# Low weight halves built by ScalarE negation plus accumulating Pool DMA, all V heads split once from PSUM, and the head-group loops unrolled

A Trainium2 kernel in raw Bass, reviewed for correctness before it was run.

## The reference

~~~python
import jax, jax.numpy as jnp
from jax import lax
import numpy as np
D_MODEL = 1024
BATCH = 1
SEQ = 512
DEPTH = 1
HEAD_DIM = 64
N_Q_HEADS = D_MODEL // HEAD_DIM
N_KV_HEADS = N_Q_HEADS // 4
D_CONV = D_MODEL
CONV_WIDTH = 3
WINDOW = 128
BLOCK = 128
D_FF = ((8 * D_MODEL // 3 + 127) // 128) * 128
EPS = 1e-6
SPLITS = [D_CONV, D_CONV, D_CONV,
          N_Q_HEADS * HEAD_DIM, N_KV_HEADS * HEAD_DIM, N_KV_HEADS * HEAD_DIM,
          D_MODEL, D_MODEL]
D_IN = sum(SPLITS)
kernel_name = "hybrid_gated_conv_swa_encoder_block"
def rms_norm(x, gain):
    xf = x.astype(jnp.float32)
    y = xf * lax.rsqrt(jnp.mean(xf * xf, axis=-1, keepdims=True) + EPS)
    return (y * gain.astype(jnp.float32)).astype(x.dtype)
def dwconv3(x, w):
    ch = x.shape[-1]
    pad = (CONV_WIDTH - 1) // 2
    return lax.conv_general_dilated(
        x, w.astype(x.dtype)[:, None, :], window_strides=(1,),
        padding=((pad, pad),), dimension_numbers=("NWC", "WIO", "NWC"),
        feature_group_count=ch)
def alibi_slopes(n_heads):
    return jnp.asarray(2.0 ** (-8.0 * np.arange(1, n_heads + 1) / n_heads), dtype=jnp.float32)
def windowed_gqa(q, k, v, sink):
    b, s, _, hd = q.shape
    g = N_Q_HEADS // N_KV_HEADS
    nb = s // BLOCK
    qb = q.reshape(b, nb, BLOCK, N_KV_HEADS, g, hd)
    def band(t):
        tp = jnp.pad(t, ((0, 0), (BLOCK, BLOCK), (0, 0), (0, 0)))
        tp = tp.reshape(b, nb + 2, BLOCK, N_KV_HEADS, hd)
        return jnp.concatenate([tp[:, :-2], tp[:, 1:-1], tp[:, 2:]], axis=2)
    kb, vb = band(k), band(v)
    scores = jnp.einsum('bnqkgd,bnjkd->bkgnqj', qb, kb).astype(jnp.float32)
    scores = scores * (1.0 / np.sqrt(hd)).astype(np.float32)
    blk = jnp.arange(nb)[:, None]
    qpos = blk * BLOCK + jnp.arange(BLOCK)[None, :]
    kpos = (blk - 1) * BLOCK + jnp.arange(3 * BLOCK)[None, :]
    dist = jnp.abs(qpos[:, :, None] - kpos[:, None, :])
    valid = (dist <= WINDOW) & (kpos[:, None, :] >= 0) & (kpos[:, None, :] < s)
    slopes = alibi_slopes(N_Q_HEADS).reshape(N_KV_HEADS, g, 1, 1, 1)
    bias = -slopes * dist.astype(jnp.float32)[None, None]
    scores = jnp.where(valid[None, None], scores + bias[None], -1e30)
    sink_b = sink.astype(jnp.float32).reshape(1, N_KV_HEADS, g, 1, 1, 1)
    m = jnp.maximum(jnp.max(scores, axis=-1, keepdims=True), sink_b)
    p = jnp.exp(scores - m)
    p = p / (jnp.sum(p, axis=-1, keepdims=True) + jnp.exp(sink_b - m))
    out = jnp.einsum('bkgnqj,bnjkd->bnqkgd', p.astype(v.dtype), vb)
    return out.reshape(b, s, N_Q_HEADS * hd)
def token_mixer(h, w_in, conv_w, q_gain, k_gain, sink, w_o):
    b, s, _ = h.shape
    proj = h @ w_in
    cb, cc, cu, q, k, v, ga, gb = jnp.split(proj, np.cumsum(SPLITS)[:-1].tolist(), axis=-1)
    y_a = cb * dwconv3(cc * cu, conv_w)
    q = rms_norm(q.reshape(b, s, N_Q_HEADS, HEAD_DIM), q_gain)
    k = rms_norm(k.reshape(b, s, N_KV_HEADS, HEAD_DIM), k_gain)
    v = v.reshape(b, s, N_KV_HEADS, HEAD_DIM)
    y_b = windowed_gqa(q, k, v, sink)
    merged = jax.nn.sigmoid(ga) * y_a + jax.nn.sigmoid(gb) * y_b
    return merged @ w_o
def conv_ffn(h, w_up, ffn_conv_w, ffn_conv_b, w_down):
    a, gbr = jnp.split(h @ w_up, 2, axis=-1)
    a = dwconv3(a, ffn_conv_w) + ffn_conv_b
    return (jax.nn.gelu(a) * gbr) @ w_down
def setup_inputs(seed: int = 0) -> dict:
    key = jax.random.key(seed)
    ks = jax.random.split(key, 16)
    nrm = jax.random.normal
    f32 = jnp.float32
    L, D = DEPTH, D_MODEL
    return {
        "x": nrm(ks[0], (BATCH, SEQ, D), f32),
        "c": nrm(ks[1], (BATCH, D), f32),
        "w_ada": nrm(ks[2], (L, D, 6 * D), f32) * (0.5 * D ** -0.5),
        "b_ada": nrm(ks[3], (L, 6 * D), f32) * 0.01,
        "norm1_gain": 1.0 + 0.02 * nrm(ks[4], (L, D), f32),
        "w_in": nrm(ks[5], (L, D, D_IN), f32) * D ** -0.5,
        "conv_w": nrm(ks[6], (L, CONV_WIDTH, D_CONV), f32) * CONV_WIDTH ** -0.5,
        "q_gain": 1.0 + 0.02 * nrm(ks[7], (L, HEAD_DIM), f32),
        "k_gain": 1.0 + 0.02 * nrm(ks[8], (L, HEAD_DIM), f32),
        "sink": 0.5 * nrm(ks[9], (L, N_Q_HEADS), f32),
        "w_o": nrm(ks[10], (L, D, D), f32) * D ** -0.5,
        "norm2_gain": 1.0 + 0.02 * nrm(ks[11], (L, D), f32),
        "w_up": nrm(ks[12], (L, D, 2 * D_FF), f32) * D ** -0.5,
        "ffn_conv_w": nrm(ks[13], (L, CONV_WIDTH, D_FF), f32) * CONV_WIDTH ** -0.5,
        "ffn_conv_b": 0.01 * nrm(ks[14], (L, D_FF), f32),
        "w_down": nrm(ks[15], (L, D_FF, D), f32) * D_FF ** -0.5,
    }
def reference(x, c, w_ada, b_ada, norm1_gain, w_in, conv_w, q_gain, k_gain, sink,
              w_o, norm2_gain, w_up, ffn_conv_w, ffn_conv_b, w_down):
    c_act = jax.nn.silu(c)
    for l in range(DEPTH):
        mod = c_act @ w_ada[l] + b_ada[l]
        sh1, sc1, g1, sh2, sc2, g2 = [t[:, None, :] for t in jnp.split(mod, 6, axis=-1)]
        h = rms_norm(x, norm1_gain[l]) * (1.0 + sc1) + sh1
        x = x + g1 * token_mixer(h, w_in[l], conv_w[l], q_gain[l], k_gain[l], sink[l], w_o[l])
        h = rms_norm(x, norm2_gain[l]) * (1.0 + sc2) + sh2
        x = x + g2 * conv_ffn(h, w_up[l], ffn_conv_w[l], ffn_conv_b[l], w_down[l])
    return x
_drawn_inputs = setup_inputs
def setup_inputs(seed=0):
    import zlib
    import numpy as np
    out = dict(_drawn_inputs(seed))
    spreads = {}
    factors = {'b_ada': 4.606,
     'norm1_gain': 7.692,
     'q_gain': 200.0,
     'k_gain': 200.0,
     'sink': 8.0,
     'norm2_gain': 64.0,
     'ffn_conv_b': 200.0}
    for name, (base, spread) in spreads.items():
        noise = np.random.default_rng([zlib.crc32(name.encode()), seed]).standard_normal(out[name].shape)
        drawn = base * np.exp(spread * noise) if base else spread * noise
        out[name] = __import__('jax').numpy.asarray(drawn.astype(out[name].dtype))
    for name, factor in factors.items():
        out[name] = (out[name] * factor).astype(out[name].dtype)
    return out
~~~

## The kernel before

This version passed the check below.

Parts that the change does not touch are left out, as marked.

~~~python
import concourse.bass as bass
from concourse import mybir
from contextlib import ExitStack
import numpy as np
class Tally:
    def __init__(self, eng, sem):
        self.eng, self.sem, self.n, self.turn = eng, sem, 0, 0
    def enter(self, i, per):
        self.start, self.per, self.turn = self.n, per, i * per
    def leave(self, turns):
        assert self.n - self.start == self.per, (self.n - self.start, self.per)
        self.n, self.turn = self.start + turns * self.per, 0
    def inc(self, ins):
        ins.then_inc(self.sem, 1)
        self.n += 1
    def link(self, ins):
        self.inc(ins)
        self.eng.wait_ge(self.sem, self.turn + self.n)
def encoder_block(nc, x, c, w_ada, b_ada, norm1_gain, w_in, conv_w, q_gain, k_gain, sink, w_o,
                  norm2_gain, w_up, ffn_conv_w, ffn_conv_b, w_down, out):
    fp32, f32r = mybir.dt.float32, mybir.dt.float32r
    ALU, ACT, AX = mybir.AluOpType, mybir.ActivationFunctionType, mybir.AxisListType
    MUL, ADD, SUB, MAX = ALU.mult, ALU.add, ALU.subtract, ALU.max
    P = 128
    S, D = x.shape[1], x.shape[2]
    KT = D // P
    NB = S // P
    HD = q_gain.shape[1]
    H = D // HD
    KV = H // 4
    HG = H // KV
    FF = w_down.shape[1]
    FT = FF // P
    PC = 2 * P
    EPS = 1e-6
    BAND = 3 * P
    MASKED = -1e35
    GELU_C, GELU_S = 0.044715, float(np.sqrt(2 / np.pi))
    RS = 1.0 / np.sqrt(HD)
    COL_B, COL_C, COL_U, COL_Q = 0, D, 2 * D, 3 * D
    COL_K = 4 * D
    COL_V = COL_K + KV * HD
    COL_GA = COL_V + KV * HD
    COL_GB = COL_GA + D
    MIX = [COL_Q, COL_C, COL_U, COL_B, COL_GA, COL_GB]
    NM = len(MIX)
    P_MIX = 2
    P_WO = P_MIX + NM * KV
    P_UP = P_WO + D // PC
    P_DOWN = P_UP + 2 * (FF // PC)
    CH = [8, 8, FT - 16]
    P_END = P_DOWN + len(CH) * (D // PC)
    PA_C, PA_B, PA_G1, PA_G2, PA_CW = 0, KT, 7 * KT, 8 * KT, 9 * KT
    PA_QG, PA_KG = 12 * KT, 12 * KT + 1
    ROWS1 = 12 * KT + 2
    PA_FW, PA_FB = ROWS1, ROWS1 + 3 * FT
    ROWS2 = 4 * FT
    HT = KT // 2
    RING = 8
    PE_ADA = [KT]
    DVE_ADA = [n for n in range(2 * KT) if n not in PE_ADA]
# ... lines 62 to 67 left out
    with ctx:
        def sb(name, shape, dt=fp32, into=ctx):
            return into.enter_context(nc.sbuf_tensor(name, shape, dt))
        def sem(name):
            return ctx.enter_context(nc.semaphore(name))
# ... lines 73 to 97 left out
        acc0 = sb("acc0", [P, 2, 2, D // 2], into=start)
        c_b = sb("c_b", [P, P], into=start)
        start.close()
        mixer = ExitStack()
        merged = sb("merged", [P, KT, S], into=mixer)
        k_st = sb("k_st", [P, 2, KV, S], f32r, into=mixer)
        v_nat = sb("v_nat", [P, NB, KV * HD], into=mixer)
        q_st = sb("q_st", [P, HG, S], f32r, into=mixer)
        v_st = sb("v_st", [P, NB, 2, HD], f32r, into=mixer)
        bias = sb("bias", [P, HG, BAND], into=mixer)
        prob = sb("prob", [P, 2, HG, BAND], into=mixer)
        pt_hi = sb("pt_hi", [P, 2, HG * P], f32r, into=mixer)
        pt_lo = sb("pt_lo", [P, 2, HG * P], f32r, into=mixer)
        ada = sb("ada", [P, 2, D], into=mixer)
        acc = sb("acc", [P, D], into=mixer)
# ... lines 113 to 123 left out
        bank = [ctx.enter_context(nc.psum_tensor(f"bank{i}", [P, S], fp32)) for i in range(8)]
        SC, TB, OB, MB = (2, 3), (4, 5), 6, 7
# ... lines 126 to 130 left out
        w_in_slot = [sem(f"w_loaded{s}") for s in range(2)]
        out_dma = [sem(f"out_stored{s}") for s in range(2)]
        const_done = sem("const_done")
        dist_done = sem("dist_done")
        bias_done = sem("bias_done")
        hi_ready = sem("hi_ready")
        lo_ready = sem("lo_ready")
        units_done = sem("units_done")
        par_t, par_c = sem("par_transposed"), sem("par_copied")
        c_t, c_th = sem("c_transposed"), sem("c_tanh")
        x_sq = sem("x_squared")
        xd_done, xr_done = sem("x_diag"), sem("x_rstd_spread")
        r_copy, xr_pool = sem("x_rstd_copied"), sem("x_normed_by_pool")
# ... lines 144 to 150 left out
        g_act, g_dve = sem("drained_by_act"), sem("drained_by_dve")
        score_free, t_free, o_free, m_free = sem("score_free"), sem("t_free"), sem("o_free"), sem("m_free")
        mix_free = sem("mix_free")
        q_sq, q_hi, q_lo = sem("q_squared"), sem("q_high"), sem("q_low")
        ssq_done, s_done, t_done, pt_h, pv_done = (sem("q_sums"), sem("scores"), sem("p_transposed"),
                                                   sem("pt_high"), sem("pv"))
        v_staged, shift_ready, exp_done, p_ready = sem("v_staged"), sem("shift_ready"), sem("exp_done"), sem("p_ready")
        ma_done = sem("branch_a_gated")
        out_low = sem("outputs_of_low_values")
        m_hi_pool = sem("merged_high_by_pool")
        m_hi, m_lo, m_lo_dve = sem("merged_high"), sem("merged_low"), sem("merged_low_last")
        x2_done, x2_sq, sum_done, ss_done, diag_done, r_done = (sem("x2"), sem("x2_squared"), sem("x2_summed"),
                                                                sem("norm2_sums"), sem("diag"), sem("rstd_spread"))
# ... lines 164 to 169 left out
        ffn_tiles = sem("ffn_tiles")
        yt_done = sem("y_transposed")
        act_done, dve_done, pool_done = sem("act_steps"), sem("dve_steps"), sem("pool_steps")
        HS = S // 2
        WO_BANK = [2, 3, 0, 1, 4, 5]
        WO_HALVES = [(0, 6, 6), (0, 7, 7), (1, 6, 4), (1, 7, 5)]
        def half(c):
            return slice(c * HS, (c + 1) * HS)
        def wo_parts(k):
            if k < HT:
                return k_st[:, 0, k, :], k_st[:, 1, k, :]
            return h_hi[:, k, :], h_lo[:, k, :]
        def by_pool(m):
# ... lines 183 to 187 left out
        def tb(f):
            return (a_buf, b_buf)[f % 4 // 2][:, f % 2, :]
        def at(i, per, n):
            return n if i is None else i * per + n
        TS = [[0, 1], [2, 3, 4], [5, 6, 7], [8, 9]]
        NT = 10
        STEPS, STEPS_UP = 36, 8
        block = ctx.enter_context(nc.Block())
        @block.sync
        def _(sp):
            def load(i, per, n, src):
                if n >= 2:
                    sp.wait_ge(lo_ready, at(i, 2 * per, 2 * n - 2))
                sp.dma_start(w_raw[:, n % 2, 0:src.shape[1], :], src).then_inc(w_in_slot[n % 2], 16)
            def parameters():
                rows = KT
                for src, n in ((b_ada, 6 * KT), (norm1_gain, KT), (norm2_gain, KT), (conv_w[0], 3 * KT)):
                    sp.dma_start(par_rows[rows:rows + n, 0:P],
                                 src.rearrange("a (f p) -> (a f) p", p=P)).then_inc(par_in, 16)
                    rows += n
                for r, src in enumerate((q_gain, k_gain)):
                    for a in range(2):
                        sp.dma_start(par_rows[rows + r:rows + r + 1, a * HD:(a + 1) * HD], src).then_inc(par_in, 16)
                sp.dma_start(par_rows[0:3 * FT, P:2 * P],
                             ffn_conv_w[0].rearrange("a (f p) -> (a f) p", p=P)).then_inc(par_in, 16)
                sp.dma_start(par_rows[3 * FT:4 * FT, P:2 * P],
                             ffn_conv_b.rearrange("a (f p) -> (a f) p", p=P)).then_inc(par_in, 16)
                sp.dma_start(sink_b[:, :], sink.to_broadcast([P, H])).then_inc(sink_in, 16)
            sp.dma_start(par_rows[0:KT, 0:P], c.rearrange("a (f p) -> (a f) p", p=P)).then_inc(c_in, 16)
            for b in range(NB):
                sp.dma_start(x_nat[:, b, :], x[0, b * P:(b + 1) * P, :]).then_inc(x_in[b], 16)
            for n in range(2 * KT):
                a, k = n // KT, n % KT
                m = n - RING
                if m in PE_ADA:
                    sp.wait_ge(pe_ada, PE_ADA.index(m) + 1)
                elif m >= 0:
                    sp.wait_ge(gemv_done, DVE_ADA.index(m) + 1)
                sp.dma_start(ada0[:, n % RING],
                             w_ada[0, k * P:(k + 1) * P, 0:2 * D].rearrange("p (s n) -> p s n", s=2)[
                                 :, :, a * (D // 2):(a + 1) * (D // 2)]).then_inc(ada0_in[n % RING], 16)
                if n == 3:
                    parameters()
                if n == 7:
                    load(None, 0, 0, wi[:, :, COL_K:COL_K + PC])
                if n == 9:
                    sp.wait_ge(par_t, 2)
                    load(None, 0, 1, wi[:, :, COL_V:COL_V + PC])
            with sp.Fori(1, KV + 1) as g1:
                g = g1 - 1
                for n in range(NM):
                    load(g, NM, P_MIX + n, wi[:, :, bass.ds(g1 * PC + (MIX[n] - PC), PC)])
                    for k in ([], [], [0, 1, 2, 3], [4, 5], [6, 7], [])[n]:
                        sp.wait_ge(gemv_done, g * KT + (G0 + k - 1))
                        sp.dma_start(ada[:, k % 2, :],
                                     w_ada[0, k * P:(k + 1) * P, bass.ds(g1 * D + D, D)]).then_inc(ada_in[k % 2], 16)
            for n in range(D // PC):
                load(None, 0, P_WO + n, wo[:, :, n * PC:(n + 1) * PC])
# ... lines 246 to 254 left out
        @block.gpsimd
        def _(pool):
            steps = Tally(pool, pool_done)
            def low(i, per, n, units=(0, 1)):
                for u in units:
                    pool.wait_ge(hi_ready, at(i, 2 * per, 2 * n + u + 1))
                    pool.tensor_tensor(w_lo[:, n % 2, u], w_raw[:, n % 2, :, u * P:(u + 1) * P],
                                       w_hi[:, n % 2, u], SUB).then_inc(lo_ready, 1)
            steps.link(pool.memset(ident[:, :], 0.0))
            pool.affine_select(out=ident[:, :], in_=ident[:, :], compare_op=ALU.not_equal, fill=1.0, base=0,
                               pattern=[[-1, P]], channel_multiplier=1).then_inc(const_done, 1)
            pool.memset(ones[:, :], 1.0).then_inc(const_done, 1)
            pool.iota(ndist[:, :], pattern=[[-1, BAND]], base=P, channel_multiplier=1,
                      allow_small_or_imprecise_dtypes=True).then_inc(const_done, 1)
# ... lines 269 to 271 left out
            steps.link(pool.affine_select(out=ndist[:, :], in_=ndist[:, :], compare_op=ALU.is_ge, fill=MASKED,
                                          base=0, pattern=[[1, BAND]], channel_multiplier=-1))
            pool.wait_ge(r_copy, 1)
            for k in range(KT):
                pool.wait_ge(xt_out, k + 1)
                pool.tensor_tensor(hT[:, k, :], xT[:, k, :], b_buf[:, 0, :], MUL).then_inc(xr_pool, 1)
            low(None, 0, 0, (0,))
            for k in range(1, HT):
                pool.wait_ge(h_h, k + 1)
                pool.wait_ge(h_f, k + 1)
                pool.tensor_tensor(h_lo[:, k, :], hb(k), h_hi[:, k, :], SUB).then_inc(h_lo_pool, 1)
            pool.wait_ge(lo_ready, 2)
            low(None, 0, 1)
            pool.wait_ge(h_ready, HT + 1)
            for h in range(HG):
                slope = float(np.float32(2.0 ** (-8.0 * (h + 1) / H)))
                pool.tensor_scalar(bias[:, h, :], ndist[:, :], slope, 1.0, MUL, MUL).then_inc(bias_done, 1)
            low(None, 0, 2)
            with pool.Fori(0, KV) as g:
                for n in range(NM):
                    if n == 5:
                        pool.wait_ge(score_free, g * (NB * HG) + (NB * HG + 2))
                    low(g, NM, P_MIX + n + 1)
                    if n == 5:
                        pool.tensor_scalar(bias[:, :, :], bias[:, :, :], 2.0 ** (-8 * HG // H), 1.0,
                                           MUL, MUL).then_inc(bias_done, 1)
            pool.wait_ge(s_done, KV * NB * HG)
            for k in range(KT - 2):
                hi, lo = wo_parts(k)
                if k < HT:
                    pool.wait_ge(mix_free, k + 3)
                    pool.tensor_scalar(hi, merged[:, k, :], 1.0, 1.0, MUL, MUL).then_inc(m_hi_pool, 1)
                    pool.wait_ge(m_hi_pool, k + 1)
                else:
                    pool.wait_ge(m_hi, k - HT + 1)
                pool.tensor_tensor(lo, merged[:, k, :], hi, SUB).then_inc(m_lo, 1)
            for n in range(P_WO + 1, P_UP + 1):
                low(None, 0, n)
            for f in range(1, KT, 2):
                pool.wait_ge(h2_f, f // 2 + 1)
                pool.tensor_tensor(h_lo[:, f, half(0)], tb(f)[:, half(0)], h_hi[:, f, half(0)],
                                   SUB).then_inc(h2_ready_pool, 1)
            low(None, 0, P_UP + 1)
            with pool.Fori(0, FF // PC) as j:
                for n in range(2):
                    low(j, 2, P_UP + n + 2)
            for n in range(P_DOWN + 2, P_END):
                low(None, 0, n)
        @block.scalar
        def _(act):
            steps = Tally(act, act_done)
            def high(i, per, n, units=(0, 1)):
                act.wait_ge(w_in_slot[n % 2], at(i, 16 * per // 2, 16 * (n // 2) + 16))
                if n >= 2:
                    act.wait_ge(units_done, at(i, 2 * per, 2 * n - 2))
                for u in units:
                    act.activation(w_hi[:, n % 2, u], w_raw[:, n % 2, :, u * P:(u + 1) * P],
                                   ACT.Copy).then_inc(hi_ready, 1)
            act.wait_ge(c_t, 1)
            act.activation(c_act[:, 1, :], bank[5][:, 0:KT], ACT.Tanh, scale=0.5).then_inc(c_th, 1)
            def table_of_roots():
                act.activation(st[:, 5, 15:16], ones[:, 0:1], ACT.Sqrt)
            act.wait_ge(const_done, 2)
            table_of_roots()
            for b in range(NB):
# ... lines 337 to 339 left out
            roots = 0
            def root(i, per, n, cols, src, dst):
                act.wait_ge(var_ready, at(i, per, n + 1))
                act.activation(st[:, dst, 0:cols], st[:, src, 0:cols], ACT.Sqrt).then_inc(root_ready, 1)
            root(None, 0, 0, NB, 1, 2)
            for m in range(KT):
                act.wait_ge(xt_done, m + 1)
                act.activation(xT[:, m, :], bank[m % 4][:, :], ACT.Copy).then_inc(xt_out, 1)
                if m == 3:
                    act.wait_ge(xr_done, 1)
                    act.activation(b_buf[:, 0, :], bank[4][:, :], ACT.Copy).then_inc(r_copy, 1)
            act.wait_ge(par_t, 2)
            for t, (r0, n) in enumerate(((0, ROWS1), (ROWS1, ROWS2))):
                act.activation(par[:, r0:r0 + n], bank[5][:, (t + 1) * P:(t + 1) * P + n], ACT.Copy).then_inc(par_c, 1)
            high(None, 0, 0)
            for k in range(KT):
                act.wait_ge(amp_done, k // HT + 1)
                act.wait_ge(xr_pool, k + 1)
                act.activation(h_hi[:, k, :], hT[:, k, :], ACT.Identity, bias=mod[:, k:k + 1],
                               scale=amp[:, 0, k:k + 1]).then_inc(h_h, 1)
                if k == HT - 1:
                    high(None, 0, 1)
            act.wait_ge(units_done, 2)
            act.wait_ge(h_ready, HT + 1)
            for b in range(NB):
                act.activation(k_nat[:, b * PC:(b + 1) * PC], bank[b][:, 0:PC], ACT.Copy).then_inc(g_act, 1)
            high(None, 0, 2)
            root(None, 0, 1, NB * KV, 1, 2)
            act.wait_ge(units_done, 4)
            act.activation(v_nat[:, 2, :], bank[6][:, 0:PC], ACT.Copy).then_inc(o_free, 1)
            for j in range(KV):
                act.wait_ge(score_free, j // 2 + 1)
                a = (j % 2) * HD
                for o in range(2):
                    act.activation(k_st[o * HD:(o + 1) * HD, 0, j, :], k_T[a:a + HD, j // 2, :],
                                   ACT.Copy).then_inc(kh_done, 1)
            with act.Fori(0, KV) as g:
                U = 2 * P_MIX
                def unit(n):
                    act.wait_ge(units_done, g * (2 * NM) + (U + n + 1))
                def query(u):
                    unit(u)
                    act.wait_ge(mix_free, g * 2 + 2)
                    act.activation(y_buf[:, u, :], bank[u][:, :], ACT.Copy).then_inc(g_act, 1)
                    act.wait_ge(g_act, g * 8 + (NB + u + 1))
                    for o in range(2):
                        r = slice(o * HD, (o + 1) * HD)
                        act.activation(q_st[r, 2 * u + o, :], y_buf[r, u, :], ACT.Copy).then_inc(q_hi, 1)
                def squares(u):
                    act.wait_ge(ssq_done, g * 2 + (u + 1))
                    act.activation(b_buf[:, u, :], bank[TB[u]][:, :], ACT.Square).then_inc(q_sq, 1)
                def conv_c(u):
                    unit(2 + u)
                    act.activation(a_buf[:, u, :], bank[u][:, :], ACT.Copy).then_inc(g_act, 1)
                def exps(b):
                    w = BAND if 0 < b < NB - 1 else 2 * P
                    act.wait_ge(shift_ready, g * NB + (b + 1))
                    for h in range(HG):
                        act.activation(prob[:, b % 2, h, 0:w], prob[:, b % 2, h, 0:w], ACT.Exp,
                                       bias=sm[:, 1, b, h:h + 1], accum_out=sm[:, 3, b, h:h + 1]).then_inc(exp_done, 1)
                    act.activation(sm[:, 4, b, :], sm[:, 2, b, :], ACT.Exp).then_inc(exp_done, 1)
                def turned_high(ts):
                    for t in ts:
                        act.wait_ge(t_done, g * NT + (t + 1))
                        act.activation(pt_hi[:, t % 2, :], bank[TB[t % 2]][:, :], ACT.Copy).then_inc(pt_h, 1)
                def heads_low(b):
                    act.wait_ge(pv_done, g * NB + (b + 1))
# ... lines 407 to 491 left out
            with act.Fori(0, FF // PC) as j:
                U = 2 * P_UP
# ... lines 494 to 532 left out
        def _(pe):
# ... lines 534 to 580 left out
                        if k == KT - 1 and (n, b) in ((0, 2), (0, 3), (1, 3), (1, 1)):
                            mm.then_inc(units_done, 1)
            pe.wait_ge(par_c, 2)
            mod_turn(0)
            pe.wait_ge(cb_done, 1)
            ada_product(PE_ADA[0])
            pe.wait_ge(lo_ready, 2)
            token_major(0, range(HT))
            pe.wait_ge(lo_ready, 4)
            pe.wait_ge(mod_read, 1)
            pe.wait_ge(gemv_done, KT + 1)
            token_major(1, range(2), (2, 3))
            mod_turn(1)
            token_major(1, range(2, HT), (2, 3))
            token_major(0, range(HT, KT))
            token_major(1, range(HT, KT), (2, 3))
            token_major(1, range(KT), (0, 1))
            pe.wait_ge(kn_ready, 1)
            for f in range(2):
                for b in range(NB):
                    mm = pe.transpose(bank[SC[f]][:, b * P:(b + 1) * P],
                                      k_nat[:, b * PC + f * P:b * PC + (f + 1) * P], ident[:, :])
                mm.then_inc(kt_done, 1)
            with pe.Fori(0, KV) as g:
                def unit_waits(n):
                    pe.wait_ge(lo_ready, g * (2 * NM) + (2 * P_MIX + n + 1))
                    if n in (6, 7, 8, 9):
                        pe.wait_ge(g_dve, g * 4 + (n - 5))
                    else:
                        pe.wait_ge(g_act, g * 8 + {0: 3, 1: 4, 2: 5, 3: 6, 4: 7, 5: 8, 10: 9, 11: 10}[n])
                def unit_half(n, a):
                    s, u = (n // 2) % 2, n % 2
# ... lines 613 to 617 left out
                def query_turn(u):
                    pe.wait_ge(g_act, g * 8 + (NB + u + 1))
                    pe.wait_ge(t_free, g * NT + 2)
                    for b in range(NB):
                        mm = pe.transpose(bank[TB[u]][:, b * P:(b + 1) * P], y_buf[:, u, b * P:(b + 1) * P],
# ... lines 623 to 635 left out
                def turn(b, i):
                    t = TS[b][i]
                    pe.wait_ge(p_ready, g * (NB * HG) + (b * HG + HG))
                    pe.wait_ge(t_free, g * NT + (t + 1))
                    for h in range(HG):
                        mm = pe.transpose(bank[TB[t % 2]][:, h * P:(h + 1) * P],
                                          prob[:, b % 2, h, i * P:(i + 1) * P], ident[:, :])
                    mm.then_inc(t_done, 1)
                def values(b, i):
                    t = TS[b][i]
                    pe.wait_ge(t_free, g * NT + (t + 3))
                    if i == 0:
                        pe.wait_ge(v_staged, g + 1)
                        pe.wait_ge(o_free, g * (2 * NB) + (2 * b + 1))
                    kb = max(b - 1, 0) + i
                    last = i == len(TS[b]) - 1
                    hi_lo = (bank[OB][:, :], v_st[:, kb], pt_hi[:, t % 2, :])
                    hi = (bank[OB][0:HD, :], v_st[:, kb, 0, :], pt_lo[:, t % 2, :])
                    for n, args in enumerate((hi, hi_lo) if last else (hi_lo, hi)):
                        mm = pe.matmul(*args, start=(i == 0 and n == 0), stop=(last and n == 1))
                    if last:
                        mm.then_inc(pv_done, 1)
                def ada_turn(a):
                    pe.wait_ge(gemv_done, g * KT + (G0 + KT))
                    pe.wait_ge(m_free, g * 2 + (a + 1))
                    for f in range(HT):
                        mm = pe.transpose(bank[MB][:, f * P:(f + 1) * P],
                                          acc[:, (a * HT + f) * P:(a * HT + f + 1) * P], ident[:, :])
                    mm.then_inc(mod_done, 1)
                SCORE_SLOT, TURN_SLOT = (6, 9, 13, 16), (11, 14, 18, 21)
# ... lines 666 to 694 left out
            def h_parts(k):
                return h_hi[:, k, :], h_lo[:, k, :]
            def g_parts(k):
                return g_hi[:, k, :], g_lo[:, k, :]
            def pair(i, per, n, banks, rhs, kn=8, k_off=0, first=True, last=True, between=None):
                for u in range(2):
                    pe.wait_ge(lo_ready, at(i, 2 * per, 2 * n + u + 1))
                    for k in range(kn):
                        mm = tile_k(n, u, k, banks[u], rhs, k_off, first and k == 0, last and k == kn - 1)
                        if between and (u, k) == (1, 3):
                            between()
                    mm.then_inc(units_done, 1)
            pe.wait_ge(score_free, 2 + KV * NB * HG)
            pe.wait_ge(lo_ready, 2 * P_WO + 2)
            for k in range(KT):
                pe.wait_ge(*((m_lo, k + 1) if k < KT - 2 else (m_lo_dve, k + 3 - KT)))
                for u in range(2):
                    mm = tile_k(P_WO, u, k, WO_BANK[u], wo_parts, 0, k == 0, k == KT - 1)
                    if k == KT - 1:
                        mm.then_inc(units_done, 1)
            pe.wait_ge(g_act, NB + 8 * KV)
            pe.wait_ge(m_free, 2 * KV + 1)
            for n in range(1, D // PC - 1):
                pair(None, 0, P_WO + n, WO_BANK[2 * n:2 * n + 2], wo_parts)
# ... lines 719 to 725 left out
                pe.wait_ge(diag_done, 2 * c + 2)
                pe.matmul(bank[1 - c][:, 0:HS], ones[:, :], y_buf[:, 1, half(c)], start=True,
                          stop=True).then_inc(r_done, 1)
            for i, (c, f, dst) in enumerate(WO_HALVES):
                if c == 1:
                    pe.wait_ge(b_free, 2)
                pe.wait_ge(lo_ready, 2 * P_WO + f + 1)
                for k in range(KT):
                    mm = tile_k(P_WO + f // 2, f % 2, k, dst, wo_parts, 0, k == 0, k == KT - 1, half(c))
                    if (i, k) == (2, 4):
                        sum_turn(0)
                    if (i, k) == (3, 4):
                        spread(0)
                mm.then_inc(units_done if c else wo_half, 1)
            pe.wait_ge(a_free, 2)
            pe.wait_ge(lo_ready, 2 * P_UP + 2)
            for c in range(2):
                for k in range(KT):
                    pe.wait_ge(*h2_signal(c * KT + k))
                    for u in range(2):
                        mm = tile_k(P_UP, u, k, 2 + u, h_parts, 0, k == 0, k == KT - 1, half(c))
                        if c == 1 and k == KT - 1:
# ... lines 748 to 752 left out
            with pe.Fori(0, FF // PC - 1) as j:
# ... lines 754 to 756 left out
                pair(j, 2, P_UP + 2, (2, 3), h_parts)
            pe.wait_ge(b_free, 2 * (FF // PC))
            pair(None, 0, P_DOWN - 1, (4, 5), h_parts)
            with pe.Fori(0, 2) as i:
# ... lines 761 to 784 left out
        def _(dve):
# ... lines 786 to 850 left out
            def h_low(k):
                dve.wait_ge(h_f, k + 1)
                dve.wait_ge(h_h, k + 1)
                dve.tensor_tensor(h_lo[:, k, :], hb(k), h_hi[:, k, :], SUB).then_inc(h_ready, 1)
            for n in range(KT):
                gemv0(n)
            mods(0)
            for k in range(HT):
                modulated(k)
                if k == 0:
                    dve.wait_ge(hi_ready, 2)
                    dve.tensor_tensor(w_lo[:, 0, 1], w_raw[:, 0, :, P:2 * P], w_hi[:, 0, 1], SUB).then_inc(lo_ready, 1)
                    h_low(0)
            for n in DVE_ADA[KT:]:
                gemv0(n)
            mods(1)
            for k in range(HT, KT):
                modulated(k)
# ... lines 869 to 872 left out
            steps.link(dve.tensor_tensor(k_sq, k_nat, k_nat, MUL))
            steps.link(dve.tensor_reduce(st[:, 0, :], k_sq.rearrange("p (a d) -> p a d", d=HD), AX.X, ADD))
            rsqrt(None, 0, 1, NB * KV, st[:, 0, 0:NB * KV], 1.0 / HD, st[:, 6, :])
            dve.tensor_tensor(k_nat.rearrange("p (a d) -> p a d", d=HD), k_nat.rearrange("p (a d) -> p a d", d=HD),
                              st[:, 6, :].unsqueeze(2).to_broadcast([P, NB * KV, HD]), MUL).then_inc(kn_ready, 1)
            dve.wait_ge(units_done, 4)
            for b, done in ((0, t_free), (1, t_free), (3, m_free)):
                dve.tensor_copy(v_nat[:, b, :], bank[4 + b][:, 0:PC]).then_inc(done, 1)
            for f in range(2):
                dve.wait_ge(kt_done, f + 1)
                dve.tensor_scalar(k_T[:, f, :], bank[SC[f]][:, :], par[:, PA_KG:PA_KG + 1], par[:, PA_QG:PA_QG + 1],
                                  MUL, MUL).then_inc(score_free, 1)
            dve.wait_ge(score_free, 2)
            for j in range(KV):
                a = (j % 2) * HD
                dve.wait_ge(kh_done, 2 * j + 2)
                for o in range(2):
                    dve.tensor_tensor(k_st[o * HD:(o + 1) * HD, 1, j, :], k_T[a:a + HD, j // 2, :],
                                      k_st[a:a + HD, 0, j, :], SUB).then_inc(kl_done, 1)
            dve.wait_ge(o_free, 1)
            dve.wait_ge(m_free, 1)
            dve.wait_ge(t_free, 2)
            dve.wait_ge(kl_done, 2 * KV)
            dve.wait_ge(sink_in, 16)
            with dve.Fori(0, KV) as g:
                steps.enter(g, STEPS)
                def gemv(k):
                    dve.wait_ge(ada_in[k % 2], g * (8 * KT) + (16 * (k // 2) + 16))
                    if k == 0:
                        ins = dve.tensor_scalar(acc[:, :], ada[:, 0, :], c_act[:, 0, 0:1], None, MUL)
                    else:
                        dve.wait_ge(gemv_done, g * KT + (G0 + k))
                        ins = dve.scalar_tensor_tensor(acc[:, :], ada[:, k % 2, :], c_act[:, 0, k:k + 1], acc[:, :],
                                                       MUL, ADD)
                    ins.then_inc(gemv_done, 1)
                def stage_values():
                    v = v_nat[:, :, bass.ds(g * HD, HD)]
                    steps.link(dve.tensor_scalar(v_st[:, :, 0, :], v, 1.0, None, MUL))
                    dve.tensor_tensor(v_st[:, :, 1, :], v, v_st[:, :, 0, :], SUB).then_inc(v_staged, 1)
                def query_low(u):
                    dve.wait_ge(q_hi, g * HG + (2 * u + 2))
                    for o in range(2):
                        r, w = slice(o * HD, (o + 1) * HD), slice((1 - o) * HD, (2 - o) * HD)
                        dve.tensor_tensor(q_st[w, 2 * u + o, :], y_buf[r, u, :], q_st[r, 2 * u + o, :],
                                          SUB).then_inc(q_lo, 1)
                def query_sums(u):
                    dve.wait_ge(q_sq, g * 2 + (u + 1))
# ... lines 920 to 924 left out
                def ada_sums(a):
                    dve.wait_ge(mod_done, g * 2 + (4 + a + 1))
                    dve.tensor_reduce(st[:, 7, a * HT:(a + 1) * HT],
                                      bank[MB][:, :].rearrange("p (f n) -> p f n", n=P), AX.X, ADD).then_inc(m_free, 1)
                def take(b, hs):
                    w = P * len(TS[b])
# ... lines 931 to 965 left out
                def conv_in(u):
                    dve.wait_ge(units_done, g * (2 * NM) + (2 * P_MIX + 4 + u + 1))
                    dve.wait_ge(g_act, g * 8 + (NB + 3 + u))
                    dve.tensor_tensor(pad[u][:, 1:S + 1], bank[u][:, :], a_buf[:, u, :], MUL).then_inc(g_dve, 1)
# ... lines 970 to 977 left out
                def conv_out(u):
                    dve.wait_ge(units_done, g * (2 * NM) + (2 * P_MIX + 6 + u + 1))
                    dve.scalar_tensor_tensor(a_buf[:, u, :], bank[u][:, :], 0.5, a_buf[:, u, :],
                                             MUL, MUL).then_inc(g_dve, 1)
# ... lines 982 to 988 left out
                    dve.wait_ge(ma_done, g * 2 + (u + 1))
                    steps.link(dve.scalar_tensor_tensor(b_buf[:, u, :], b_buf[:, u, :], 1.0, y_buf[:, u, :], ADD, MUL))
                    dve.scalar_tensor_tensor(merged[:, bass.ds(g * 2 + u, 1), :].rearrange("p a n -> p (a n)"),
                                             b_buf[:, u, :], 0.5, a_buf[:, u, :], MUL, ADD).then_inc(mix_free, 1)
                gemv(0)
                gemv(1)
                stage_values()
                query_low(0)
                gemv(2)
                gemv(3)
                query_sums(0)
                query_low(1)
                query_sums(1)
# ... lines 1002 to 1041 left out
                heads_out(3)
                dve.wait_ge(m_free, g * 2 + 3)
                steps.link(dve.tensor_tensor(mod[:, bass.ds(g * KT + 2 * KT, KT)], st[:, 7, 0:KT],
                                             par[:, bass.ds(g * KT + (PA_B + 2 * KT), KT)], ADD))
                dve.wait_ge(o_free, g * (2 * NB) + (2 * NB + 1))
                merge(0)
                merge(1)
                steps.leave(KV)
            steps.link(dve.scalar_tensor_tensor(amp[:, 1, :], mod[:, 4 * KT:5 * KT], 1.0, par[:, PA_G2:PA_G2 + KT],
                                                ADD, MUL))
            for k in range(KT - 2, KT):
                dve.wait_ge(m_hi, k - HT + 1)
                dve.tensor_tensor(h_lo[:, k, :], merged[:, k, :], h_hi[:, k, :], SUB).then_inc(m_lo_dve, 1)
            for f in range(KT - 1):
                if f < KT - 2:
                    dve.wait_ge(units_done, 2 * P_WO + f + 1)
                    dve.scalar_tensor_tensor(xT[:, f, :], bank[WO_BANK[f]][:, :], mod[:, 2 * KT + f:2 * KT + f + 1],
                                             xT[:, f, :], MUL, ADD).then_inc(b_free if f in (4, 5) else x2_done, 1)
# ... lines 1060 to 1066 left out
            def residual_half(i):
# ... lines 1068 to 1070 left out
                else:
                    dve.wait_ge(units_done, 2 * P_WO + f + 1)
                dve.scalar_tensor_tensor(xT[:, f, half(c)], bank[src][:, half(c)], mod[:, 2 * KT + f:2 * KT + f + 1],
                                         xT[:, f, half(c)], MUL, ADD).then_inc(x2_half, 1)
# ... lines 1075 to 1177 left out
_INS = ["x", "c", "w_ada", "b_ada", "norm1_gain", "w_in", "conv_w", "q_gain", "k_gain", "sink", "w_o",
        "norm2_gain", "w_up", "ffn_conv_w", "ffn_conv_b", "w_down"]
def kernel(**inputs):
# ... lines 1181 to 1186 left out
    for name in _INS:
        a = _np.ascontiguousarray(inputs[name])
        arrays[f"in_{name}_dram"] = a
        args.append(nc.dram_tensor(f"in_{name}_dram", a.shape, _mybir.dt.from_np(a.dtype), kind="ExternalInput").ap())
    shape = inputs["x"].shape
    out = nc.dram_tensor("out_0_dram", shape, _mybir.dt.float32, kind="ExternalOutput").ap()
# ... lines 1193 to 1196 left out
~~~

## The change

The low half of every weight chunk is no longer subtracted on GpSimd. ScalarE writes the negated rounded weight into `w_lo`, and a Pool-queue DMA with `accum_op=ADD` adds the raw weight, leaving `w_raw - w_hi`. V is split once for all KV heads straight from its PSUM banks into a larger `v_st`, which removes `v_nat` and the per-group staging. The head-group loops become Python loops so that indices and semaphore targets are static, and completion moves from `lo_ready` to one DMA semaphore per slot and half.

~~~diff
--- before.py
+++ after.py
@@ -100,11 +100,10 @@
         start.close()
         mixer = ExitStack()
         merged = sb("merged", [P, KT, S], into=mixer)
         k_st = sb("k_st", [P, 2, KV, S], f32r, into=mixer)
-        v_nat = sb("v_nat", [P, NB, KV * HD], into=mixer)
         q_st = sb("q_st", [P, HG, S], f32r, into=mixer)
-        v_st = sb("v_st", [P, NB, 2, HD], f32r, into=mixer)
+        v_st = sb("v_st", [P, NB, KV, 2, HD], f32r, into=mixer)
         bias = sb("bias", [P, HG, BAND], into=mixer)
         prob = sb("prob", [P, 2, HG, BAND], into=mixer)
         pt_hi = sb("pt_hi", [P, 2, HG * P], f32r, into=mixer)
         pt_lo = sb("pt_lo", [P, 2, HG * P], f32r, into=mixer)
@@ -133,9 +132,10 @@
         const_done = sem("const_done")
         dist_done = sem("dist_done")
         bias_done = sem("bias_done")
         hi_ready = sem("hi_ready")
-        lo_ready = sem("lo_ready")
+        neg_ready = sem("minus_high_ready")
+        lo_in = [[sem(f"low_added{s}{u}") for u in range(2)] for s in range(2)]
         units_done = sem("units_done")
         par_t, par_c = sem("par_transposed"), sem("par_copied")
         c_t, c_th = sem("c_transposed"), sem("c_tanh")
         x_sq = sem("x_squared")
@@ -153,9 +153,9 @@
         mix_free = sem("mix_free")
         q_sq, q_hi, q_lo = sem("q_squared"), sem("q_high"), sem("q_low")
         ssq_done, s_done, t_done, pt_h, pv_done = (sem("q_sums"), sem("scores"), sem("p_transposed"),
                                                    sem("pt_high"), sem("pv"))
-        v_staged, shift_ready, exp_done, p_ready = sem("v_staged"), sem("shift_ready"), sem("exp_done"), sem("p_ready")
+        v_high, shift_ready, exp_done, p_ready = sem("v_high"), sem("shift_ready"), sem("exp_done"), sem("p_ready")
         ma_done = sem("branch_a_gated")
         out_low = sem("outputs_of_low_values")
         m_hi_pool = sem("merged_high_by_pool")
         m_hi, m_lo, m_lo_dve = sem("merged_high"), sem("merged_low"), sem("merged_low_last")
@@ -172,8 +172,13 @@
         act_done, dve_done, pool_done = sem("act_steps"), sem("dve_steps"), sem("pool_steps")
         HS = S // 2
         WO_BANK = [2, 3, 0, 1, 4, 5]
         WO_HALVES = [(0, 6, 6), (0, 7, 7), (1, 6, 4), (1, 7, 5)]
+        V_ORDER = (2, 3, 0, 1)
+        def v_heads(b):
+            return bank[4 + b][:, 0:PC].rearrange("p (j d) -> p j d", d=HD)
+        def wait_low(eng, i, per, n, u):
+            eng.wait_ge(lo_in[n % 2][u], at(i, 8 * per, 16 * (n // 2) + 16))
         def half(c):
             return slice(c * HS, (c + 1) * HS)
         def wo_parts(k):
             if k < HT:
@@ -190,15 +195,16 @@
         def at(i, per, n):
             return n if i is None else i * per + n
         TS = [[0, 1], [2, 3, 4], [5, 6, 7], [8, 9]]
         NT = 10
-        STEPS, STEPS_UP = 36, 8
+        STEPS_UP = 8
         block = ctx.enter_context(nc.Block())
         @block.sync
         def _(sp):
             def load(i, per, n, src):
                 if n >= 2:
-                    sp.wait_ge(lo_ready, at(i, 2 * per, 2 * n - 2))
+                    for u in range(2):
+                        wait_low(sp, i, per, n - 2, u)
                 sp.dma_start(w_raw[:, n % 2, 0:src.shape[1], :], src).then_inc(w_in_slot[n % 2], 16)
             def parameters():
                 rows = KT
                 for src, n in ((b_ada, 6 * KT), (norm1_gain, KT), (norm2_gain, KT), (conv_w[0], 3 * KT)):
@@ -232,10 +238,10 @@
                     load(None, 0, 0, wi[:, :, COL_K:COL_K + PC])
                 if n == 9:
                     sp.wait_ge(par_t, 2)
                     load(None, 0, 1, wi[:, :, COL_V:COL_V + PC])
-            with sp.Fori(1, KV + 1) as g1:
-                g = g1 - 1
+            for g in range(KV):
+                g1 = g + 1
                 for n in range(NM):
                     load(g, NM, P_MIX + n, wi[:, :, bass.ds(g1 * PC + (MIX[n] - PC), PC)])
                     for k in ([], [], [0, 1, 2, 3], [4, 5], [6, 7], [])[n]:
                         sp.wait_ge(gemv_done, g * KT + (G0 + k - 1))
@@ -257,10 +263,11 @@
             steps = Tally(pool, pool_done)
             def low(i, per, n, units=(0, 1)):
                 for u in units:
                     pool.wait_ge(hi_ready, at(i, 2 * per, 2 * n + u + 1))
-                    pool.tensor_tensor(w_lo[:, n % 2, u], w_raw[:, n % 2, :, u * P:(u + 1) * P],
-                                       w_hi[:, n % 2, u], SUB).then_inc(lo_ready, 1)
+                    pool.wait_ge(neg_ready, at(i, 2 * per, 2 * n + u + 1))
+                    pool.dma_start(w_lo[:, n % 2, u], w_raw[:, n % 2, :, u * P:(u + 1) * P],
+                                   accum_op=ADD).then_inc(lo_in[n % 2][u], 16)
             steps.link(pool.memset(ident[:, :], 0.0))
             pool.affine_select(out=ident[:, :], in_=ident[:, :], compare_op=ALU.not_equal, fill=1.0, base=0,
                                pattern=[[-1, P]], channel_multiplier=1).then_inc(const_done, 1)
             pool.memset(ones[:, :], 1.0).then_inc(const_done, 1)
@@ -274,21 +281,20 @@
             pool.wait_ge(r_copy, 1)
             for k in range(KT):
                 pool.wait_ge(xt_out, k + 1)
                 pool.tensor_tensor(hT[:, k, :], xT[:, k, :], b_buf[:, 0, :], MUL).then_inc(xr_pool, 1)
-            low(None, 0, 0, (0,))
+            low(None, 0, 0)
             for k in range(1, HT):
                 pool.wait_ge(h_h, k + 1)
                 pool.wait_ge(h_f, k + 1)
                 pool.tensor_tensor(h_lo[:, k, :], hb(k), h_hi[:, k, :], SUB).then_inc(h_lo_pool, 1)
-            pool.wait_ge(lo_ready, 2)
             low(None, 0, 1)
             pool.wait_ge(h_ready, HT + 1)
             for h in range(HG):
                 slope = float(np.float32(2.0 ** (-8.0 * (h + 1) / H)))
                 pool.tensor_scalar(bias[:, h, :], ndist[:, :], slope, 1.0, MUL, MUL).then_inc(bias_done, 1)
             low(None, 0, 2)
-            with pool.Fori(0, KV) as g:
+            for g in range(KV):
                 for n in range(NM):
                     if n == 5:
                         pool.wait_ge(score_free, g * (NB * HG) + (NB * HG + 2))
                     low(g, NM, P_MIX + n + 1)
@@ -311,11 +317,10 @@
                 pool.wait_ge(h2_f, f // 2 + 1)
                 pool.tensor_tensor(h_lo[:, f, half(0)], tb(f)[:, half(0)], h_hi[:, f, half(0)],
                                    SUB).then_inc(h2_ready_pool, 1)
             low(None, 0, P_UP + 1)
-            with pool.Fori(0, FF // PC) as j:
-                for n in range(2):
-                    low(j, 2, P_UP + n + 2)
+            for n in range(P_UP + 2, P_DOWN + 2):
+                low(None, 0, n)
             for n in range(P_DOWN + 2, P_END):
                 low(None, 0, n)
         @block.scalar
         def _(act):
@@ -326,8 +331,10 @@
                     act.wait_ge(units_done, at(i, 2 * per, 2 * n - 2))
                 for u in units:
                     act.activation(w_hi[:, n % 2, u], w_raw[:, n % 2, :, u * P:(u + 1) * P],
                                    ACT.Copy).then_inc(hi_ready, 1)
+                    act.activation(w_lo[:, n % 2, u], w_raw[:, n % 2, :, u * P:(u + 1) * P],
+                                   ACT.Copy, scale=-1.0).then_inc(neg_ready, 1)
             act.wait_ge(c_t, 1)
             act.activation(c_act[:, 1, :], bank[5][:, 0:KT], ACT.Tanh, scale=0.5).then_inc(c_th, 1)
             def table_of_roots():
                 act.activation(st[:, 5, 15:16], ones[:, 0:1], ACT.Sqrt)
@@ -365,16 +372,17 @@
                 act.activation(k_nat[:, b * PC:(b + 1) * PC], bank[b][:, 0:PC], ACT.Copy).then_inc(g_act, 1)
             high(None, 0, 2)
             root(None, 0, 1, NB * KV, 1, 2)
             act.wait_ge(units_done, 4)
-            act.activation(v_nat[:, 2, :], bank[6][:, 0:PC], ACT.Copy).then_inc(o_free, 1)
+            for b in V_ORDER:
+                act.activation(v_st[:, b, :, 0, :], v_heads(b), ACT.Copy).then_inc(v_high, 1)
             for j in range(KV):
                 act.wait_ge(score_free, j // 2 + 1)
                 a = (j % 2) * HD
                 for o in range(2):
                     act.activation(k_st[o * HD:(o + 1) * HD, 0, j, :], k_T[a:a + HD, j // 2, :],
                                    ACT.Copy).then_inc(kh_done, 1)
-            with act.Fori(0, KV) as g:
+            for g in range(KV):
                 U = 2 * P_MIX
                 def unit(n):
                     act.wait_ge(units_done, g * (2 * NM) + (U + n + 1))
                 def query(u):
@@ -583,11 +591,13 @@
             pe.wait_ge(par_c, 2)
             mod_turn(0)
             pe.wait_ge(cb_done, 1)
             ada_product(PE_ADA[0])
-            pe.wait_ge(lo_ready, 2)
+            wait_low(pe, None, 0, 0, 0)
+            wait_low(pe, None, 0, 0, 1)
             token_major(0, range(HT))
-            pe.wait_ge(lo_ready, 4)
+            wait_low(pe, None, 0, 1, 0)
+            wait_low(pe, None, 0, 1, 1)
             pe.wait_ge(mod_read, 1)
             pe.wait_ge(gemv_done, KT + 1)
             token_major(1, range(2), (2, 3))
             mod_turn(1)
@@ -600,11 +610,11 @@
                 for b in range(NB):
                     mm = pe.transpose(bank[SC[f]][:, b * P:(b + 1) * P],
                                       k_nat[:, b * PC + f * P:b * PC + (f + 1) * P], ident[:, :])
                 mm.then_inc(kt_done, 1)
-            with pe.Fori(0, KV) as g:
+            for g in range(KV):
                 def unit_waits(n):
-                    pe.wait_ge(lo_ready, g * (2 * NM) + (2 * P_MIX + n + 1))
+                    wait_low(pe, g, NM, P_MIX + n // 2, n % 2)
                     if n in (6, 7, 8, 9):
                         pe.wait_ge(g_dve, g * 4 + (n - 5))
                     else:
                         pe.wait_ge(g_act, g * 8 + {0: 3, 1: 4, 2: 5, 3: 6, 4: 7, 5: 8, 10: 9, 11: 10}[n])
@@ -644,14 +654,13 @@
                 def values(b, i):
                     t = TS[b][i]
                     pe.wait_ge(t_free, g * NT + (t + 3))
                     if i == 0:
-                        pe.wait_ge(v_staged, g + 1)
                         pe.wait_ge(o_free, g * (2 * NB) + (2 * b + 1))
                     kb = max(b - 1, 0) + i
                     last = i == len(TS[b]) - 1
-                    hi_lo = (bank[OB][:, :], v_st[:, kb], pt_hi[:, t % 2, :])
-                    hi = (bank[OB][0:HD, :], v_st[:, kb, 0, :], pt_lo[:, t % 2, :])
+                    hi_lo = (bank[OB][:, :], v_st[:, kb, g], pt_hi[:, t % 2, :])
+                    hi = (bank[OB][0:HD, :], v_st[:, kb, g, 0, :], pt_lo[:, t % 2, :])
                     for n, args in enumerate((hi, hi_lo) if last else (hi_lo, hi)):
                         mm = pe.matmul(*args, start=(i == 0 and n == 0), stop=(last and n == 1))
                     if last:
                         mm.then_inc(pv_done, 1)
@@ -697,16 +706,17 @@
             def g_parts(k):
                 return g_hi[:, k, :], g_lo[:, k, :]
             def pair(i, per, n, banks, rhs, kn=8, k_off=0, first=True, last=True, between=None):
                 for u in range(2):
-                    pe.wait_ge(lo_ready, at(i, 2 * per, 2 * n + u + 1))
+                    wait_low(pe, i, per, n, u)
                     for k in range(kn):
                         mm = tile_k(n, u, k, banks[u], rhs, k_off, first and k == 0, last and k == kn - 1)
                         if between and (u, k) == (1, 3):
                             between()
                     mm.then_inc(units_done, 1)
             pe.wait_ge(score_free, 2 + KV * NB * HG)
-            pe.wait_ge(lo_ready, 2 * P_WO + 2)
+            wait_low(pe, None, 0, P_WO, 0)
+            wait_low(pe, None, 0, P_WO, 1)
             for k in range(KT):
                 pe.wait_ge(*((m_lo, k + 1) if k < KT - 2 else (m_lo_dve, k + 3 - KT)))
                 for u in range(2):
                     mm = tile_k(P_WO, u, k, WO_BANK[u], wo_parts, 0, k == 0, k == KT - 1)
@@ -728,18 +738,19 @@
                           stop=True).then_inc(r_done, 1)
             for i, (c, f, dst) in enumerate(WO_HALVES):
                 if c == 1:
                     pe.wait_ge(b_free, 2)
-                pe.wait_ge(lo_ready, 2 * P_WO + f + 1)
+                wait_low(pe, None, 0, P_WO + f // 2, f % 2)
                 for k in range(KT):
                     mm = tile_k(P_WO + f // 2, f % 2, k, dst, wo_parts, 0, k == 0, k == KT - 1, half(c))
                     if (i, k) == (2, 4):
                         sum_turn(0)
                     if (i, k) == (3, 4):
                         spread(0)
                 mm.then_inc(units_done if c else wo_half, 1)
             pe.wait_ge(a_free, 2)
-            pe.wait_ge(lo_ready, 2 * P_UP + 2)
+            wait_low(pe, None, 0, P_UP, 0)
+            wait_low(pe, None, 0, P_UP, 1)
             for c in range(2):
                 for k in range(KT):
                     pe.wait_ge(*h2_signal(c * KT + k))
                     for u in range(2):
@@ -857,10 +868,8 @@
             mods(0)
             for k in range(HT):
                 modulated(k)
                 if k == 0:
-                    dve.wait_ge(hi_ready, 2)
-                    dve.tensor_tensor(w_lo[:, 0, 1], w_raw[:, 0, :, P:2 * P], w_hi[:, 0, 1], SUB).then_inc(lo_ready, 1)
                     h_low(0)
             for n in DVE_ADA[KT:]:
                 gemv0(n)
             mods(1)
@@ -875,10 +884,12 @@
             rsqrt(None, 0, 1, NB * KV, st[:, 0, 0:NB * KV], 1.0 / HD, st[:, 6, :])
             dve.tensor_tensor(k_nat.rearrange("p (a d) -> p a d", d=HD), k_nat.rearrange("p (a d) -> p a d", d=HD),
                               st[:, 6, :].unsqueeze(2).to_broadcast([P, NB * KV, HD]), MUL).then_inc(kn_ready, 1)
             dve.wait_ge(units_done, 4)
-            for b, done in ((0, t_free), (1, t_free), (3, m_free)):
-                dve.tensor_copy(v_nat[:, b, :], bank[4 + b][:, 0:PC]).then_inc(done, 1)
+            for n, b in enumerate(V_ORDER):
+                dve.wait_ge(v_high, n + 1)
+                dve.tensor_tensor(v_st[:, b, :, 1, :], v_heads(b), v_st[:, b, :, 0, :],
+                                  SUB).then_inc((t_free, t_free, o_free, m_free)[b], 1)
             for f in range(2):
                 dve.wait_ge(kt_done, f + 1)
                 dve.tensor_scalar(k_T[:, f, :], bank[SC[f]][:, :], par[:, PA_KG:PA_KG + 1], par[:, PA_QG:PA_QG + 1],
                                   MUL, MUL).then_inc(score_free, 1)
@@ -893,10 +904,9 @@
             dve.wait_ge(m_free, 1)
             dve.wait_ge(t_free, 2)
             dve.wait_ge(kl_done, 2 * KV)
             dve.wait_ge(sink_in, 16)
-            with dve.Fori(0, KV) as g:
-                steps.enter(g, STEPS)
+            for g in range(KV):
                 def gemv(k):
                     dve.wait_ge(ada_in[k % 2], g * (8 * KT) + (16 * (k // 2) + 16))
                     if k == 0:
                         ins = dve.tensor_scalar(acc[:, :], ada[:, 0, :], c_act[:, 0, 0:1], None, MUL)
@@ -904,12 +914,8 @@
                         dve.wait_ge(gemv_done, g * KT + (G0 + k))
                         ins = dve.scalar_tensor_tensor(acc[:, :], ada[:, k % 2, :], c_act[:, 0, k:k + 1], acc[:, :],
                                                        MUL, ADD)
                     ins.then_inc(gemv_done, 1)
-                def stage_values():
-                    v = v_nat[:, :, bass.ds(g * HD, HD)]
-                    steps.link(dve.tensor_scalar(v_st[:, :, 0, :], v, 1.0, None, MUL))
-                    dve.tensor_tensor(v_st[:, :, 1, :], v, v_st[:, :, 0, :], SUB).then_inc(v_staged, 1)
                 def query_low(u):
                     dve.wait_ge(q_hi, g * HG + (2 * u + 2))
                     for o in range(2):
                         r, w = slice(o * HD, (o + 1) * HD), slice((1 - o) * HD, (2 - o) * HD)
@@ -991,9 +997,8 @@
                     dve.scalar_tensor_tensor(merged[:, bass.ds(g * 2 + u, 1), :].rearrange("p a n -> p (a n)"),
                                              b_buf[:, u, :], 0.5, a_buf[:, u, :], MUL, ADD).then_inc(mix_free, 1)
                 gemv(0)
                 gemv(1)
-                stage_values()
                 query_low(0)
                 gemv(2)
                 gemv(3)
                 query_sums(0)
@@ -1045,9 +1050,8 @@
                                              par[:, bass.ds(g * KT + (PA_B + 2 * KT), KT)], ADD))
                 dve.wait_ge(o_free, g * (2 * NB) + (2 * NB + 1))
                 merge(0)
                 merge(1)
-                steps.leave(KV)
             steps.link(dve.scalar_tensor_tensor(amp[:, 1, :], mod[:, 4 * KT:5 * KT], 1.0, par[:, PA_G2:PA_G2 + KT],
                                                 ADD, MUL))
             for k in range(KT - 2, KT):
                 dve.wait_ge(m_hi, k - HT + 1)
~~~

## The check

The check is the build for the chip, then a run in the instruction-level simulator with its race detector on. The run must end, and the outputs must be finite and agree with the reference within bounds. The ways it can end:

A. it passes
B. a data race: two accesses to the same memory (SBUF, PSUM or DRAM) that nothing orders, a PSUM bank conflict among them
C. a semaphore race: a wait that different increments can meet, or an increment or clear that is not ordered with a wait and can change what the wait sees
D. deadlock or hang: instructions wait on each other for ever, whether the build finds the cycle, the simulator stops, or the run times out
E. NaN or inf turns up in an output or on the way
F. wrong values: finite, but they differ from the reference by more than the check allows
G. a read of memory that was never written or still holds another tile's data, or an access out of bounds
H. the build refuses the kernel: no space, an operand or instruction that the hardware rules do not allow, or a check of the builder such as low-precision accumulation
I. the chip stops the program with an error

## The review, before the run

**`w_lo`: ACT writes, DMA accumulates, PE reads.** ACT's negation in `high` sits behind `act.wait_ge(units_done, at(i, 2 * per, 2 * n - 2))`. Both units of chunk n-2 have therefore been read by PE, the same guard `w_hi` already had. Pool issues the DMA only after `neg_ready` reaches 2n+u+1, and ACT increments it once per unit in that order. PE waits on `lo_in[n % 2][u]`. That also covers `w_hi`, because Pool waited on `hi_ready` before issuing. Safe.

**`w_raw` reuse.** SP's load n waits on both halves of chunk n-2. Each of those DMAs started after ACT's two reads of that half, so no reader is left. In the last down-projection group, rows 6 and 7 hold an older chunk; they are initialised.

**DMA semaphore arithmetic.** The target is `at(i, 8 * per, 16 * (n // 2) + 16)`.
- For g with per=6, each slot gets three chunks a trip, 48 = 8·6.
- For j with per=2, one chunk, 16.
- For i with per=6, three chunks again, 48.
- With 64 chunks in total, the final value is 512.

The next DMA on one semaphore is chunk n+2. It needs ACT's `high(n+2)`, which needs SP's load n+2, which waited for DMA n. Two DMAs never share a semaphore in flight, so partial increments cannot satisfy a wait early.

**Pool trip counts.** Chunks 0, 1, 2, then 3 to 26 in the g loop, then 27 to 30, then 31. `range(P_UP + 2, P_DOWN + 2)` gives 22, matching 11 trips of two. No chunk is skipped or doubled. Chunk 0's second half moved from DVE to Pool, and its DVE code is gone.

**V banks.** ACT reads banks 6, 7, 4, 5 and DVE follows one behind on `dve.wait_ge(v_high, n + 1)`, so the two are never in one bank together. DVE's increments still total t_free 2, o_free 1, m_free 1, and each comes after ACT's read.

**`v_staged` removed.** For g=0, b=0, o_free≥1 proves only token block 2. But `values` also waits for t_free≥3. The first two increments are the splits of blocks 0 and 1, last in DVE's order. The third frees a transposed-probability bank. GpSimd cannot read PSUM, and the low part is a subtraction, so DVE very likely issues it, after its pre-loop waits on o_free, m_free and t_free. `v_st` is never rewritten, so later groups have no write-after-read hazard.

**Shapes.** `v_heads(b)` is [128,4,64], matching `v_st[:, b, :, 0, :]`. `v_st[:, kb, g]` is [128,2,64] as before. The DMA operands are both [128,8,128] with 512-byte runs.

**Loops and Tally.** With `enter` and `leave` removed, turn stays 0 and n counts real increments, so `link` remains exact. `at` tests `is None`, so g=0 is handled.

**SBUF.** `v_st` grows to 8 KiB while 4 KiB of `v_nat` goes, a net +2 KiB. The visible buffers leave a few KiB of room. Mixer tensors overlay the start buffers. ACT's early `v_st` write follows units_done≥4, amp_done≥2 and h_ready, and Pool's shifted `bias` write follows `h_ready, HT + 1`. Those start buffers are dead by then.

**Numerics.** Rounding is symmetric in sign, so the negated copy equals -hi and the sum is the old subtraction.

**Least trust: the accumulating DMA.** Its source is `w_raw`, which appears to be fp32, and its destination `w_lo` appears to be f32r. The Trainium skill's DMA page allows both cast and accumulate from GpSimd, but it does not show them combined. A refusal would be H. If the source were rounded before the add, `w_lo` would be zero, and gains scaled by 200 would expose it as F. Reading the destination as fp32, adding, and rounding on write is the natural behaviour. The design is otherwise consistent.

No new wait cycle appears: ACT gains no waits, and DVE's `v_high` wait precedes anything ACT then needs from it.

A 0.60, B 0.06, C 0.03, D 0.04, E 0.01, F 0.09, G 0.02, H 0.13, I 0.02
Forecast: A.

## The result

The version passed the check. It also gave the right result on a Trainium2 chip.

## Why

The result decides the outcome. The reasons below come from the printed lines, since no run with a part left out is shown.

**`w_lo` has three users in a fixed order.**
- ACT writes the negated rounding and increments `neg_ready`.
- Pool issues the DMA behind `pool.wait_ge(neg_ready, at(i, 2 * per, 2 * n + u + 1))`.
- PE waits in `wait_low`.
- ACT's next write to that slot sits behind `act.wait_ge(units_done, at(i, 2 * per, 2 * n - 2))`, so PE has finished with chunk n-2.

The Trainium skill's page "DMA: Bandwidth & Descriptors" says that an accumulating DMA reads its destination and writes it later, with nothing holding the bytes. Waiting on `hi_ready` alone would leave ACT's second activation unordered with the DMA, a data race (not run).

**The semaphore counts are exact.** Slot 0 takes chunks 0, 2, 4, 6, 8 in turn, so chunk 8, in the head loop's second trip, is the fifth and its target must be 80. As g=1, n=2 the formula gives 48 + 32 = 80. As chunk n=8 of g=0 it gives 64 + 16 = 80.

The sync engine's load of chunk n waits for both halves of chunk n-2, and ACT needs that load before Pool can issue DMA n. Each of the four semaphores therefore has at most one DMA in flight. The two halves of a chunk can be in flight together, since Pool does not wait for the first to land before it issues the second. On one shared semaphore, increments from both could meet the first half's wait before its data had landed (not run).

**The chunk ranges join up.** P_WO is 26, P_UP 30, P_DOWN 52 and P_END 64. Pool covers 0 to 2, 3 to 26, 27 to 30, 31, then `range(P_UP + 2, P_DOWN + 2)`, which is 32 to 53, then 54 to 63.

**The V split keeps ACT and DVE out of one bank.** DVE takes block `V_ORDER[n]` only after `dve.wait_ge(v_high, n + 1)`, and both walk the banks in the same order. Dropping that wait would let both read one PSUM bank at once and let DVE read an unwritten high half (not run).

**`v_staged` can go.** The last two blocks in `V_ORDER` are 0 and 1, and both signal `t_free`. DVE passes `dve.wait_ge(t_free, 2)` before it enters the head loop, and PE's `query_turn` waits for `t_free` at `g * NT + 2`. The value matmuls wait for 3 or more. With the DVE queue in order, all four blocks are split by then. `v_st` is not rewritten afterwards, so later trips need no signal.

**No wait cycle.** On ACT, the four V copies come after `high(None, 0, 2)` and the root, and before the `score_free` wait of the `k_st` loop. On DVE, the V splits come after `kn_ready` and before `k_T`, which raises `score_free`. Chunk 2's load needs the low halves of both units of chunk 0, `par_t` and early `gemv_done` counts, all issued earlier. Had the V copies stood after the `k_st` loop, ACT would wait for `score_free` while DVE waited for `v_high` ahead of raising it: a deadlock (not run).

**Numbers.** If the rounding is symmetric in sign, `w_raw + (-w_hi)` equals the old subtraction, and the pass agrees with that. The correct values also speak against the DMA rounding the source to the narrow format first, which would have emptied the low half; the check's bounds are not printed, so they do not prove it.

**Not settled.** The allocations of `w_raw` and `w_lo` are left out, so their dtypes are inferred. Whether the sum is rounded on the write is not shown. Neither is the SBUF total; only the net growth of 2 KiB per partition can be counted. Several users of `t_free` and `o_free` in the head loop are left out too.

## On a chip

A simulator pass leaves open how the real DMA engines time and round a read-modify-write into `w_lo`, which the Trainium skill's DMA page describes as unprotected between the read and the write. Here the chip run gave the right result, and the code's semaphore waits are what keep other accesses away. How that result would vary over many chip runs is not shown.

## The review in hindsight

The forecast was right. The deciding step was "Two DMAs never share a semaphore in flight, so partial increments cannot satisfy a wait early", reached by following the chain from DMA n through load n+2 and ACT's `high(n+2)` to the next DMA. Together with the per-trip counts it closed the semaphore questions.

The doubt over the accumulating DMA was fairly placed: nothing printed showed an accumulate from fp32 into f32r. The run showed that the build takes this DMA and that the values stay within the check's bounds; how the sum is rounded stays open.

One step was weaker than it needed to be. For the missing `v_staged`, the review said of the third `t_free` increment that "DVE very likely issues it". The printed `query_turn` waits for `t_free` at `g * NT + 2`, and DVE's own `dve.wait_ge(t_free, 2)` stands before its loop, so `query_low`, which fills the other half of `q_st`, comes after all four splits. That chain needs no guess about who issues the third increment.

The deadlock check was also brief. "ACT gains no waits" is true, and the review named DVE's `v_high` wait. What it left unsaid is that the place of the V copies ahead of ACT's `score_free` wait clears that new edge.

## What to carry to other kernels

When a compute instruction is replaced by an accumulating DMA, check that the wait before it covers the write that seeds the destination, not just the write of a related buffer. Where a wait is for one DMA's data and not for the total of all in flight, give each DMA that can be in flight its own semaphore, and prove from the reload chain that the next DMA on it cannot start early. When a signal is removed, find the remaining wait that implies it and check the order in which the producer issues its parts. When one engine's work moves ahead of another's, place both in code order and look for a cycle.
